# A change to a kernel

A Trainium2 kernel in raw Bass. Each change is traced through the code before it is run; then its result is given, and at the end why.

## The inputs

From the reference program:

~~~python
D_MODEL = 1024
BATCH = 1
SEQ = 1024
DEPTH = 1
DEC_BATCH = 8
DEC_SEQ = 1
PAST_LEN = 4096
PAGE_SIZE = 128
R_HEADS = 8
R_HEAD = 64
D_R = R_HEADS * R_HEAD
W_LORA = 64
A_LORA = 64
D_SHIFT = 3 * D_R + W_LORA + A_LORA
RWKV_SPLITS = (D_R, 2 * D_R, 3 * D_R, 3 * D_R + W_LORA)
RWKV_GN_EPS = 64e-5
N_HEADS = 8
N_KV = 2
HEAD_DIM = 64
D_N = N_HEADS * HEAD_DIM
D_KV = N_KV * HEAD_DIM
CMP_LEN = 32
CMP_STRIDE = 16
CMP_RATIO = CMP_LEN // CMP_STRIDE
SEL_BLOCK = 64
SEL_RATIO = SEL_BLOCK // CMP_STRIDE
N_SELECT = 16
WINDOW = 512
Q_BLOCK = 128
N_BRANCH = 3
P_DIM = 256
NORM_EPS = 1e-6
IN_SIZES = (D_SHIFT, D_R, D_N, D_KV, D_KV, D_KV, D_KV, D_KV, D_KV, N_BRANCH * N_HEADS, D_N, 2 * D_MODEL)
IN_SPLITS = tuple(int(c) for c in np.cumsum(IN_SIZES)[:-1])
D_IN = sum(IN_SIZES)
kernel_name = 'hybrid_rwkv7_nsa_decode_step'
~~~

The reference program's inputs, by name, type and shape:

~~~text
x_prompt: float32 [1, 1024, 1024]
x_sample: float32 [8, 1, 1024]
cache_k_cmp: float32 [1, 320, 128, 2, 64]
cache_v_cmp: float32 [1, 320, 128, 2, 64]
cache_k_sel: float32 [1, 320, 128, 2, 64]
cache_v_sel: float32 [1, 320, 128, 2, 64]
cache_k_win: float32 [1, 8, 512, 2, 64]
cache_v_win: float32 [1, 8, 512, 2, 64]
state_wkv: float32 [1, 8, 8, 64, 64]
state_shift: float32 [1, 8, 1664]
page_table: int32 [8, 32]
p_prompt: float32 [1, 1, 1024, 256]
p_sample: float32 [1, 8, 1, 256]
norm_g: float32 [1, 1024]
w_in: float32 [1, 1024, 6040]
rwkv_mu: float32 [1, 1664]
rwkv_w0: float32 [1, 512]
rwkv_wB: float32 [1, 64, 512]
rwkv_a0: float32 [1, 512]
rwkv_aB: float32 [1, 64, 512]
rwkv_k_k: float32 [1, 512]
rwkv_k_a: float32 [1, 512]
rwkv_r_k: float32 [1, 8, 64]
rwkv_ln_w: float32 [1, 512]
rwkv_ln_b: float32 [1, 512]
cmp_w1: float32 [1, 2, 2, 16, 64, 64]
cmp_b1: float32 [1, 2, 64]
cmp_w2: float32 [1, 2, 64, 64]
proj_r: float32 [1, 512, 1024]
proj_n: float32 [1, 512, 1024]
w_out: float32 [1, 1024, 1024]
w_pe: float32 [1, 256, 1024]
pe_norm_g: float32 [1, 1024]
w_pg: float32 [1, 1024, 1024]
final_norm_g: float32 [1024]
~~~

## The kernel

This version passes the check below. Parts that the changes do not touch are left out, as marked.

~~~python
from contextlib import ExitStack
import concourse.bass as bass
from concourse import mybir
F32 = mybir.dt.float32
I32 = mybir.dt.int32
ALU = mybir.AluOpType
ACT = mybir.ActivationFunctionType
AX = mybir.AxisListType
P = 128
D = 1024
KC = D // P
NP = 1024
NB = 8
NT = NP // P
TT = NP + NB
CG = TT // 3
HD = 64
# ... lines 18 to 23 left out
KVW = 6 * 128 + 24
# ... lines 25 to 32 left out
V_NG, V_MU, V_W0, V_A0, V_KK, V_KA, V_RK, V_LW, V_LB, V_B1 = 0, 8, 21, 25, 29, 33, 37, 41, 45, 49
# ... lines 34 to 36 left out
class Order:
    def __init__(self, eng, sem):
        self.eng, self.sem, self.n = eng, sem, 0
    def __call__(self, ins):
        self.n += 1
        ins.then_inc(self.sem, 1)
        self.eng.wait_ge(self.sem, self.n)
        return ins
class Stage(ExitStack):
    def __init__(self, nc):
        super().__init__()
        self.nc, self.sems = nc, []
    def sem(self, name):
        self.sems.append(self.nc.alloc_semaphore(name))
        return self.sems[-1]
    def __exit__(self, *exc):
        done = super().__exit__(*exc)
        if self.sems and exc[0] is None:
            self.nc.clear_and_free_semaphores(self.sems)
            self.nc.all_engine_barrier()
        return done
class Stores:
    def __init__(self, sem):
        self.sem, self.n = sem, 0
# ... lines 61 to 65 left out
def bc(ap, axis, n):
    a = ap.unsqueeze(axis)
    shape = list(a.shape)
    shape[axis] = n
    return a.broadcast_to(shape)
def sample_step(nc, k, x, o, ctx):
# ... lines 72 to 91 stand in the diff
    def turn(pe):
        for a in range(6):
            last = nc.tensor.transpose(k.ps[0:4 * NB, 4 + a // 4, (a % 4) * P:(a % 4 + 1) * P],
                                       k.svT[:, a, :, :].rearrange("p b q -> p (b q)"), k.ident[:])
        last.then_inc(vt_ps, 1)
    def copy(act):
        act.wait_ge(vt_ps, 1)
        nc.scalar.activation(vt[:, 0:4, :], k.ps[0:4 * NB, 4, :].rearrange("p (a n) -> p a n", n=P), ACT.Copy).then_inc(vt_o, 1)
# ... lines 100 to 106 stand in the diff
        order = Order(dve, od)
        def over_v(a):
            return bc(v[:, a, :], 1, HD)
        def over_k(ap):
# ... lines 111 to 126 stand in the diff
        order(nc.vector.tensor_tensor(sq[:], out[:], out[:], ALU.mult))
        order(nc.vector.tensor_reduce(var[:], sq[:], AX.X, ALU.add))
        nc.vector.tensor_scalar(var[:], var[:], 1.0 / HD, GN_EPS, ALU.mult, ALU.add).then_inc(sqd, 1)
        dve.wait_ge(root, 1)
        order(nc.vector.reciprocal(var[:], var[:]))
        order(nc.vector.scalar_tensor_tensor(out=out[:], in0=out[:], scalar=var[:, 0:1], in1=lw[:], op0=ALU.mult,
# ... lines 133 to 138 stand in the diff
            src = k.ps[h, 6, 0:NR].rearrange("p (b t q) -> p q t b", b=NB, q=2)
            order(nc.vector.tensor_tensor(k.bon_s[h], src[:, q], k.bon_s[h], ALU.add))
        order(nc.vector.tensor_tensor(k.zgr[:, :, NP:TT], k.bon_s[:], k.zgr[:, :, NP:TT], ALU.mult))
    def root_(act):
        act.wait_ge(sqd, 1)
        nc.scalar.activation(var[:], var[:], ACT.Sqrt).then_inc(root, 1)
    def turn_back(pe):
        pe.wait_ge(dupd, 2)
# ... lines 147 to 164 stand in the diff
        def _(sp):
# ... lines 166 to 185 stand in the diff
                    u = 2 * i + h
                    if u >= 4:
                        pe.wait_ge(out_a, u - 3)
                    for c in range(KC):
                        if i == 0 and h == 0:
                            pe.wait_ge(in_w[c], 16)
# ... lines 192 to 218 stand in the diff
    r, c = p[:, None] % HD, np.arange(HD)[None, :]
    t = {"ident": np.eye(P), "ident2": (r == c), "upper1": (r < c) & (r // 2 == c // 2), "lower": c < r}
    t["level_mask"] = np.stack([(r // (2 * b) == c // (2 * b)) & (r // b % 2 == 1) & (c // b % 2 == 0)
                                for b in (1,) + LEVELS], 1)
    t["gmask"] = np.concatenate([r <= c, r < c], 1)
    t["chunk_mask"] = np.broadcast_to(np.arange(HT) % HD != 0, (P, HT))
    slopes = 2.0 ** (-np.arange(1, 9.0))
    dist = p[:, None] - (np.arange(W_SEL)[None] - (NP - P))
    sel = np.where(dist >= 0, dist, BIG)
    dist = p[:, None] - (np.arange(W_WIN)[None] - 512)
    win = np.where((dist >= 0) & (dist <= 512), dist, BIG)
    dist = p[:, None] - 16 * (np.arange(W_CMP)[None] - 8 * (NT - 1)) - 15.5
    cmp = np.where(dist >= 15.5, dist, BIG)
    t["dist"] = np.concatenate([sel, win, cmp], 1)
    head_slope = slopes[np.arange(NPAIR)[None] + 4 * (p[:, None] // HD)]
    t["q_scale"] = -HD ** -0.5 / head_slope
    t["q_unscale"] = head_slope
    t["seen"] = (p >= 31)[:, None]
    q, r = np.arange(NROW), np.arange(8.0)
    pages = np.arange(NPAGE)[:, None, None]
# ... lines 239 to 256 left out
PAGE_TABLES = ("page_of", "mod8")
# ... lines 258 to 260 left out
def project_input(nc, k, x, o):
    ring, w_ring = 4, 4
    order = ([(n, g) for g in range(3) for n in range(Z_FIRST)] + [(n, g) for n in range(Z_FIRST, ZT) for g in range(3)])
    place = {ng: u for u, ng in enumerate(order)}
    done_at = [1 + max(place[n, g] for g in range(3)) for n in range(ZT)]
    with Stage(nc) as ctx:
        def sb(name, shape):
            return ctx.enter_context(nc.sbuf_tensor(name, shape, F32))
        rows = sb("vec_rows", [NV, P])
        xt, sq = sb("x_tok", [P, NT + 1, D]), sb("x_sq", [P, D])
        ss, sd, eps = sb("x_ss", [P, NT + 1]), sb("x_sd", [P, NT + 1]), sb("x_eps", [P, 1])
# ... lines 272 to 280 left out
        squared, rooted, rs_done, normed, turned, out_a, out_v = (ctx.sem(n) for n in (
# ... lines 282 to 284 left out
        summed, copied = ctx.sem("z_summed"), ctx.sem("z_copied")
        saved, last_t, last_o = ctx.sem("z_saved"), ctx.sem("z_last_turned"), ctx.sem("z_last_copied")
        diffed, mixed, lora_in = ctx.sem("z_diffed"), ctx.sem("z_mixed"), ctx.sem("tanh_done")
        block = ctx.enter_context(nc.Block())
# ... lines 289 to 339 left out
        def _(pool):
            nc.gpsimd.memset(rows[:], 0.0).then_inc(zeroed, 1)
            nc.gpsimd.memset(k.ident[:], 0.0).then_inc(zeroed, 1)
            nc.gpsimd.memset(k.bdones[:], 0.0).then_inc(zeroed, 1)
            nc.gpsimd.memset(eps[:], NORM_EPS).then_inc(zeroed, 1)
            nc.gpsimd.memset(k.ones[:], 1.0).then_inc(zeroed, 1)
            pool.wait_ge(zeroed, 5)
            nc.gpsimd.affine_select(out=k.ident[:], in_=k.ident[:], compare_op=ALU.not_equal, fill=1.0, base=0,
                                    pattern=[[-1, P]], channel_multiplier=1).then_inc(eye_made, 1)
            pool.wait_ge(st_o, 1)
            for n, t in enumerate(Z_TILES):
                if n >= ring:
                    pool.wait_ge(mixed, n - ring + 1)
                pool.wait_ge(copied, done_at[n])
                s = d[:, n % ring, :]
                nc.gpsimd.tensor_scalar(s[:, 0:1], k.zT[:, t, 0:1], -1.0, None, ALU.mult).then_inc(diffed, 1)
                nc.gpsimd.tensor_tensor(s[:, 1:NP], k.zT[:, t, 0:NP - 1], k.zT[:, t, 1:NP], ALU.subtract).then_inc(diffed, 1)
                nc.gpsimd.tensor_tensor(s[:, NP:TT], st[:, t, :], k.zT[:, t, NP:TT], ALU.subtract).then_inc(diffed, 1)
        @block.tensor
        def _(pe):
            def turn(i):
                pe.wait_ge(normed, i + 1)
                m = tokens(i)
                for b in range(2):
                    if i > 2:
                        pe.wait_ge(out_v if b else out_a, 1 if i == 3 else i)
# ... lines 366 to 369 left out
                    last.then_inc(turned, 1)
            def product(u):
# ... lines 372 to 375 left out
                pe.wait_ge(out_a, last_tile + 1)
                pe.wait_ge(out_v, last_tile + 1)
                if u >= 6:
                    pe.wait_ge(copied, u - 5)
# ... lines 380 to 385 left out
            nc.tensor.transpose(k.ps[:, 0, 0:NV], rows[:], k.ident[0:NV, 0:NV]).then_inc(vec_t, 1)
# ... lines 387 to 389 left out
            for u in range(len(order)):
# ... lines 391 to 393 left out
                if u == NT:
                    pe.wait_ge(in_st, 16)
                    pe.wait_ge(out_v, NT + 1)
# ... lines 397 to 493 left out
NU = 2 * NPAIR
# ... lines 495 to 507 left out
    for first, width in side_columns(i // 3)[i % 3]:
# ... lines 509 to 518 left out
    before = early + sum(SIDE_FIRST) + (m - 1) * sum(SIDE_SLOTS)
    n = before + sum((SIDE_LAST if m == NU else SIDE_SLOTS)[:slot])
    return SIDE_TOTAL if m == NU and slot == len(SIDE_LAST) else n
def rwkv_prompt(nc, k, x, o):
    with Stage(nc) as ctx:
        w, s = Named(), Named()
        def sb(name, shape):
            return ctx.enter_context(nc.sbuf_tensor(name, shape, F32))
# ... lines 527 to 537 left out
        w.V, w.B, w.K = (sb(f"rw_{n}", [P, 2, 4, HD]) for n in ("V", "B", "K"))
        w.X, w.XT, w.T1 = (sb(f"rw_{n}", [P, 8, HD]) for n in ("X", "XT", "T1"))
# ... lines 540 to 548 left out
        (s.sgw, s.sga, s.ksqd, s.eid, s.end, s.endsd, s.exd, s.sqd, s.rnroot, s.rsroot) = (ctx.sem(f"rw_{n}_done") for n in (
            "sig_w", "sig_a", "k_squared", "ei", "en", "ends", "ex", "o_squared", "k_root", "o_root"))
        (s.a_out, s.v_out, s.b_out, s.k_out, s.y_out, s.xt_out, s.wq_out, s.o_out, s.side_out) = (
            ctx.sem(f"rw_{n}_out") for n in ("a", "v", "b", "k", "y", "xt", "wq", "o", "side"))
# ... lines 553 to 560 left out
        block = ctx.enter_context(nc.Block())
# ... lines 562 to 589 left out
        def _(sp):
            w_rows = x.w_in[0].rearrange("(c p) n -> p c n", p=P)
            for i in range(2, SIDE_TILES):
                sp.wait_ge(s.side, 3 * (i - 1))
                load_side(sp, w.side, k.in_side, w_rows, i)
            sp.wait_ge(s.st_out, NPAIR)
            k.stores(sp.dma_start(o.p_wkv[0, 0].rearrange("h v n -> v h n"), k.wkv[:]))
            k.stores.wait(sp)
# ... lines 598 to 887 left out
        def _(act):
            copied = [0]
# ... lines 890 to 947 left out
            def turned(dst, bank):
# ... lines 949 to 1085 left out
        def _(dve):
# ... lines 1087 to 1131 left out
            def centre(m):
# ... lines 1133 to 1135 left out
                nc.vector.tensor_tensor(w.xc[:], w.oT[:, m % 2, :], k.ps[:, 5, :], ALU.subtract).then_inc(s.cent, 1)
# ... lines 1137 to 1195 left out
            for m in range(NU):
# ... lines 1197 to 1214 left out
                nc.vector.tensor_tensor(w.XT[:], gu[:, :, 1, :], bc(k.tab["upper1"][:], 1, 8), ALU.mult).then_inc(s.xu, 1)
# ... lines 1216 to 1220 left out
                nc.vector.tensor_tensor(w.X[:], w.X[:], idb, ALU.add).then_inc(s.x_out, 1)
# ... lines 1222 to 1292 left out
                                          ).then_inc(s.st_out, 1)
                if m + 2 < NU:
                    k_scale(m + 2)
            centre(NU - 1)
            var_eps(NU - 1)
            o_recip(NU - 1)
# ... lines 1299 to 1360 stand in the diff
        for kv in range(2):
            for u in range(2):
                sp.dma_start(w1[half * HD:(half + 1) * HD, kv, :, u, :],
                             x.cmp_w1[0, kv, u].rearrange("j d e -> d j e")).then_inc(sem, 16)
                n += 1
    sp.dma_start(w2[:], x.cmp_w2[0].rearrange("k e f -> e k f")).then_inc(sem, 16)
# ... lines 1367 to 1415 stand in the diff
class PromptPlan:
    def __init__(self):
        self.N = 4 * NT
        self.steps, self.last_step = [], []
        for n in range(self.N):
            i = AT_ORDER[n % NT]
            full, rest = [], []
            for br, w in ((1, self.width(n, 1)), (2, self.width(n, 2)), (0, NCMP)):
                for lo in range(0, w, 512):
                    part = (n, br, lo, min(512, w - lo), lo + 512 >= w)
                    (full if part[3] == 512 else rest).append(part)
            packed = []
            for part in rest:
# ... lines 1429 to 1467 left out
        for (n, br, g), m in self.freed.items():
            first = min(s for s, parts in enumerate(self.steps) for part in parts if part[0] == n and part[1] == br)
            assert m is None or where["T", self.last_piece[m]] < where["S", first], (n, br, g, m)
    def turns(self, s, queue, waiting, ready):
# ... lines 1472 to 1475 left out
        self.events += [("V", pc) for pc in waiting] + [("T", pc) for pc in now]
# ... lines 1477 to 1499 left out
def attend_prompt(nc, k, x, o):
    plan = PromptPlan()
    NPT = AT_SLOTS
    with Stage(nc) as ctx:
        def sb(name, shape):
            return ctx.enter_context(nc.sbuf_tensor(name, shape, F32))
# ... lines 1506 to 1509 left out
        scored, masked, expd, capped, coef, scaled, pt_ps, pt_a, pt_v, pvd, gatedo = (ctx.sem(n) for n in (
# ... lines 1511 to 1513 left out
        block = ctx.enter_context(nc.Block())
# ... lines 1515 to 1530 left out
        def _(sp):
            sp.dma_start(k.xn_dram, k.xnT[:]).then_inc(xn_out, 16)
            w1 = k.cw1[:].rearrange("p a j u e -> p (a j u e)").rearrange("p (j d u e) -> p j d u e", j=16, d=2, u=2)
            assert load_block_weights(sp, x, w1, 0, in_w1) == BLOCK_DMAS
            store_tokens(sp, k, x, o)
            k.stores.wait(sp)
            sp.wait_ge(xn_out, 16)
            sp.wait_ge(in_w1, 16 * BLOCK_DMAS)
        @block.tensor
        def _(pe):
# ... lines 1541 to 1553 left out
            def turn(pc):
# ... lines 1555 to 1563 left out
                last.then_inc(pt_ps, 1)
# ... lines 1565 to 1585 left out
        def copied(pc):
# ... lines 1587 to 1618 left out
        def _(dve):
            exped = [0]
            def mask(s):
                dve.wait_ge(scored, s + 1)
                at = 0
                for n, br, lo, w, final in plan.steps[s]:
# ... lines 1625 to 1627 left out
                    dist = k.dist_sel if br == 1 else k.dist_near
# ... lines 1629 to 1672 left out
        def _(pool):
            for n in range(plan.N):
                j, i = n // NT, AT_ORDER[n % NT]
                pool.wait_ge(coef, n + 1)
                for br in (1, 2, 0):
                    for g in range(2):
                        at, gate = column(n, br, g), 8 * br + 4 * g + j
                        every = region(n, br, g, 0, plan.width(n, br))
                        nc.gpsimd.tensor_scalar(every, every, ls[:, at:at + 1], k.gates[:, i, gate:gate + 1], ALU.mult,
                                                ALU.mult).then_inc(scaled, 1)
CHUNK_TABLES = ("cmp_bias",)
LATER_TABLES = ("dup8", "slot_no", "block_pos", "slot_of", "own_row", "win_bias", "unit_of")
NPAGE = 32
PAST = 4096
NSLOT = 15
NROW = NSLOT * 8
# ... lines 1689 to 1700 left out
def compress_sample(nc, k, x):
    ring, units = 4, [(kv, q) for kv in range(2) for q in range(NB // 2)]
    with Stage(nc) as ctx:
        def sb(name, shape, dt=F32):
            return ctx.enter_context(nc.sbuf_tensor(name, shape, dt))
        w1 = [k.cw1[:].rearrange("p a j u e -> p (a j u e)").rearrange("p (j d u e) -> p j d u e", j=16, d=2, u=2),
              sb("cmp_w1v", [P, 16, 2, 2, HD])]
        w2 = k.cw2
# ... lines 1709 to 1713 left out
        first, hid = sb("s_first", [HD, 1 + 4 * 256]), sb("s_hid", [HD, 1 + 4 * 256])
        kcT = sb("s_kcT", [P, 2, 256])
        in_tab, in_later, in_w, in_xn = (ctx.sem(n) for n in ("in_tab", "in_later_tabs", "in_cmp_w1v", "in_xnT"))
        in_c = [ctx.sem(f"in_chunks{n}") for n in range(ring)]
        zeroed, qz, tr, conv, fd, hd, sd, w2p, w2o, scd, sco = (ctx.sem(n) for n in (
            "sc_zeroed", "q_spread", "c_turned",
            "c_conv", "c_first", "c_hidden", "c_silu", "c_w2", "c_w2_out", "c_scored", "c_scores_out"))
        block = ctx.enter_context(nc.Block())
        rows = [c[0].rearrange("n (q j) g d -> (n q) (j g d)", j=16) for c in (x.cache_k_cmp, x.cache_v_cmp)]
        NU = len(units)
# ... lines 1724 to 1728 left out
        def _(sp):
            for n in CHUNK_TABLES:
                sp.dma_start(k.tab[n][:], x.tab[n]).then_inc(in_tab, 16)
            sp.wait_ge(tr, 4)
            assert load_block_weights(sp, x, w1[1], 1, in_w) == BLOCK_DMAS
            for n in LATER_TABLES:
                sp.dma_start(k.tab[n][:], x.tab[n]).then_inc(in_later, 16)
            sp.wait_ge(conv, NU - 1)
            sp.dma_start(k.xnT[:], k.xn_dram).then_inc(in_xn, 16)
            sp.wait_ge(tr, 4 * NU)
            mg_rows = x.w_in[0].rearrange("(c p) n -> p c n", p=P)
            for n in range(2):
                sp.dma_start(spare[:, n * D:(n + 1) * D].rearrange("p (c n) -> p c n", n=P),
                             mg_rows[:, :, OFF_MGR + n * P:OFF_MGR + (n + 1) * P]).then_inc(k.in_mg[n], 16)
            sp.wait_ge(in_later, 16 * len(LATER_TABLES))
            sp.wait_ge(in_xn, 16)
        @block.gpsimd
        def _(pool):
            nc.gpsimd.memset(first[:, 0:1], 0.0).then_inc(zeroed, 1)
            nc.gpsimd.memset(hid[:, 1024:1025], 0.0).then_inc(zeroed, 1)
            nc.gpsimd.memset(k.qbd[:], 0.0).then_inc(zeroed, 1)
            n = 0
            for kv, q in units:
                for m in range(4):
                    if n >= ring:
                        pool.wait_ge(tr, n - ring + 1)
                    b, hf = 2 * q + m // 2, m % 2
                    pool.indirect_dma_start(out=raw[n % ring].rearrange("p q b -> p (q b)"), out_offset=None, in_=rows[kv],
                                            in_offset=bass.IndirectOffsetOnAxis(ap=k.chunk_idx[:, hf, b:b + 1], axis=0)
                                            ).then_inc(in_c[n % ring], 16)
                    n += 1
        @block.tensor
        def _(pe):
            def convolve(v, part):
                kv, s, dh = units[v][0], v % 2, part // 2
# ... lines 1764 to 1770 left out
            def project(v):
                kv, s = units[v][0], v % 2
# ... lines 1773 to 1814 left out
        def _(act):
            def second_out(v):
                kv, q = units[v]
# ... lines 1818 to 1826 left out
            for v in range(NU):
                kv = units[v][0]
# ... lines 1829 to 1833 left out
                nc.scalar.activation(by_block(first[:, 1:1025]), conv_out(slice(0, HD), v % 2), ACT.Identity,
                                     bias=k.vec[0:HD, V_B1 + kv:V_B1 + kv + 1]).then_inc(fd, 1)
# ... lines 1836 to 1839 left out
        def _(dve):
# ... lines 1841 to 1844 left out
            def turn(v):
# ... lines 1846 to 1878 left out
class MergeGates:
    def __init__(self, nc, k, x, ctx, banks, place):
        self.nc, self.k, self.banks, self.w, self.in_w = nc, k, banks, place, k.in_mg
        self.summed, self.copied = ctx.sem("mg_summed"), ctx.sem("mg_sigmoid")
        self.rows = x.w_in[0].rearrange("(c p) n -> p c n", p=P)
        self.at, self.out = 0, 0
    def load(self, sp, n):
# ... lines 1886 to 1932 left out
def attend_sample(nc, k, x):
    NBG, NBLK, HB = 2 * NB, 64, 32
    with Stage(nc) as ctx:
        def sb(name, shape):
            return ctx.enter_context(nc.sbuf_tensor(name, shape, F32))
# ... lines 1938 to 1943 left out
        kT = [kT01[:, 0], kT01[:, 1], kT23[:, 0], kT23[:, 1]]
        kwT = [kT01[:, 0, 0:4], kT01[:, 0, 4:8], kT01[:, 1, 0:4], kT01[:, 1, 4:8]]
        prob, probT = sb("sel_prob", [P, 8, P]), sb("sel_probT", [P, 8, P])
        dist, slope = sb("sel_dist", [P, 8, P]), sb("slope_of", [P, NBG, HB])
# ... lines 1948 to 1965 left out
        od, c_lowd, c_turned, c_dgd, c_spread, c_shift, c_exp, c_sums = (ctx.sem(n) for n in (
            "chain_order", "c_low_done", "c_low_turned", "c_diag_done", "c_low_spread", "c_shifted", "c_exped", "c_sums_ps"))
        w_lowd, w_turned, w_dgd, w_spread, w_shift, w_exp, w_sums, w_done = (ctx.sem(n) for n in (
            "w_low_done", "w_low_turned", "w_diag_done", "w_low_spread", "w_shifted", "w_exped", "w_sums_ps", "w_normed"))
        pgd, pt_, dupd, dupr, rowt, rowo, rowc, sp_, idx_ok, distd = (ctx.sem(n) for n in (
            "pg_done", "pg_turned", "pages_dup", "rows_of_pages", "slots_done", "slots_turned", "slots_copied", "slots_spread", "sel_idx_ok",
            "sel_dist_done"))
# ... lines 1973 to 1977 left out
        summed, turned = ctx.sem("s_units_summed"), ctx.sem("s_units_turned")
        mg = MergeGates(nc, k, x, ctx, (6, 7), place[:, 2 * D:4 * D].rearrange("p (r c n) -> p r c n", r=2, n=P))
        block = ctx.enter_context(nc.Block())
# ... lines 1981 to 1985 left out
        def _(sp):
            sp.dma_start(kw, x.cache_k_win[0].rearrange("b (p r) g d -> p b (r g d)", r=4)).then_inc(in_kw, 16)
            sp.dma_start(tie, x.tab["tie_mask"]).then_inc(in_t, 16)
            sp.wait_ge(zeroed, 4)
            sp.dma_start(dist[0:NBG], x.tab["sel_dist"].rearrange("n (r q) -> n r q", q=P)).then_inc(in_d, 16)
            sp.dma_start(slope[0:NBG], x.tab["slope_of"].rearrange("n (u l) -> n u l", l=HB)).then_inc(in_d, 16)
            for dst, at in ((ring_k, 2 * P), (ring_v[0], 3 * P)):
                sp.dma_start(dst[NROW:P, :, 0:P], bc(k.row_s[:, at:at + P], 1, 4)).then_inc(in_own, 16)
            sp.dma_start(vw, x.cache_v_win[0].rearrange("b (p r) g d -> p b (r g d)", r=4)).then_inc(in_vw, 16)
            for n in range(2, 4):
                mg.load(sp, n)
            sp.wait_ge(wpv, 1)
            sp.wait_ge(in_own, 32)
            sp.dma_start(ring_v[1][NROW:P], ring_v[0][NROW:P]).then_inc(in_own1, 16)
            for n in range(4, KC):
                mg.load(sp, n)
            sp.wait_ge(ktr, 32)
            for u in range(2):
                load_merge_pair(sp, k, x, u)
# ... lines 2005 to 2246 left out
            nc.vector.tensor_scalar(k.sel_idx[:], k.ps[0:NROW, 2, P:P + NBG], k.tab["mod8"][0:NROW, 0:1], None,
                                    ALU.add).then_inc(idx_ok, 1)
# ... lines 2249 to 2317 left out
        summed, copied, added, gated, sigd, joined, s_made, tx_made, tz_made = (ctx.sem(n) for n in (
            "m_summed", "m_copied", "m_added", "m_gated", "m_sigmoid", "m_joined", "m_operands", "m_input_sums", "m_branch_sums"))
        block = ctx.enter_context(nc.Block())
# ... lines 2321 to 2360 left out
        def _(sp):
            for u in range(2, MERGE_UNITS):
                sp.wait_ge(summed, 14 * (last_round(u - 2) + 1))
                load_merge_pair(sp, k, x, u)
                if u == GATE_UNITS + 1:
                    sp.wait_ge(summed, 14 * GATE_UNITS)
                    sp.dma_start(k.w_out[:], x.w_out[0].rearrange("(c p) n -> p c n", p=P)).then_inc(in_wo, 16)
            sp.wait_ge(in_wo, 16)
# ... lines 2369 to 2504 left out
        def _(pool):
            for r in range(GATE_UNITS + 1, MERGE_ROUNDS, 2):
                u, n = unit_of(r)
                for b, (j, h) in enumerate(((0, 0), (1, 1), (0, 1), (1, 0))):
                    for i in range(2):
                        f = u % 4 + 4 * j
                        pool.wait_ge(gated, 8 * (r - GATE_UNITS) + 2 * b + i + 1)
                        to = k.mT[:, f, columns(i, h)]
                        nc.gpsimd.tensor_tensor(to, to, gate_block(f, i, h), ALU.add).then_inc(joined, 1)
def finish_tokens(nc, k, x, o):
    Q, LO, NPR = D // 4, NP - 24, NT // 2
    BA, BB, BCC = (0, 1), 2, 3
    with Stage(nc) as ctx:
        def sb(name, shape):
            return ctx.enter_context(nc.sbuf_tensor(name, shape, F32))
# ... lines 2520 to 2547 left out
        block = ctx.enter_context(nc.Block())
# ... lines 2549 to 2602 left out
        def _(pe):
            def product(name, u):
                left, right, bank, first = factors(name, u)
# ... lines 2606 to 2665 left out
            def turn(p):
# ... lines 2667 to 2768 left out
        def _(act):
            def turned(v):
# ... lines 2771 to 2796 left out
            def square_y(p, j, half, ready, count):
                v, first = 2 * p + j, half == 1
# ... lines 2799 to 2874 left out
        def _(dve):
            def operand_sums(u):
# ... lines 2877 to 2888 left out
                nc.vector.tensor_tensor(to[3], part(0, 1, p), to[1], ALU.subtract).then_inc(s_made, 1)
# ... lines 2890 to 2910 left out
            def gated(p, half, n):
# ... lines 2912 to 2933 left out
            def weight_sums(w, n, done):
                if n:
                    dve.wait_ge(done, n)
                to, one, other = ((wot[:, 0], w[:, 0:4, cols(1)], w[:, 0:4, cols(0)]), (wot[:, 1], w[:, 4:8, cols(1)], wot[:, 0]),
                                  (w[:, 0:4, cols(1)], w[:, 4:8, cols(1)], w[:, 0:4, cols(1)]),
                                  (wot[:, 2], w[:, 4:8, cols(0)], wot[:, 1]))[n]
                nc.vector.tensor_tensor(to, one, other, ALU.subtract).then_inc(done, 1)
            dve.wait_ge(zeroed, 4)
            for t in range(4):
                rows = slice(32 * t, 32 * (t + 1))
                nc.vector.tensor_copy(quad[rows, :].rearrange("p (a n) -> p a n", n=32), bc(k.ident[rows, rows], 1, 4)).then_inc(made, 1)
# ... lines 2945 to 2951 left out
            for p in range(NPR):
# ... lines 2953 to 2966 left out
                if p == 0:
                    for c in range(2):
                        for hf in range(2):
                            dve.wait_ge(p_t, 2 * c + hf + 1)
                            nc.vector.tensor_copy(pT[:, c, hf * 512:(hf + 1) * 512], k.ps[:, 4 + 2 * c + hf, :]).then_inc(p_o, 1)
                    dve.wait_ge(sht_ps, 1)
                    nc.vector.tensor_copy(pT[:, :, NP:TT], k.ps[:, 1, 256:256 + 2 * NB].rearrange("p (a b) -> p a b", b=NB)).then_inc(p_o, 1)
# ... lines 2974 to 3013 left out
def hybrid_trunk(nc, tables, ins, outs):
    x, o = Named(), Named()
    x.tab = tables
# ... lines 3017 to 3022 left out
     o.p_shift, o.sk_cmp, o.sv_cmp, o.sk_sel, o.sv_sel, o.sk_win, o.sv_win, o.s_wkv, o.s_shift) = outs
    with ExitStack() as ctx:
        k = Named()
        k.tab = {}
        def sb(name, shape, dt=F32):
            return ctx.enter_context(nc.sbuf_tensor(name, shape, dt))
        k.stores = Stores(ctx.enter_context(nc.semaphore("stored")))
# ... lines 3030 to 3034 left out
        k.ps = ctx.enter_context(nc.psum_tensor("ps", [P, 8, 512], F32))
        k.ident = sb("ident", [P, P])
# ... lines 3037 to 3040 left out
        k.vec = sb("vec", [P, NV])
        k.omka = sb("omka", [P, NPAIR])
        early = ctx.enter_context(ExitStack())
        def sb(name, shape):
            return early.enter_context(nc.sbuf_tensor(name, shape, F32))
# ... lines 3046 to 3052 left out
        k.tab["seen"], k.tab["q_unscale"] = sb("seen", [P, 1]), sb("q_unscale", [P, NPAIR])
        k.zgr, k.zgn, k.qT = zT[:, 0:4, :], zT[:, 4:8, :], zT[:, 8:12, :]
        with ExitStack() as rw:
            for n in RW_TABLES:
                k.tab[n] = rw.enter_context(nc.sbuf_tensor(n, list(x.tab[n].shape), F32))
            k.lora = rw.enter_context(nc.sbuf_tensor("rw_lora", [P, DR], F32))
            k.side_w = rw.enter_context(nc.sbuf_tensor("rw_side_w", [P, 2, KC, P], F32))
            k.last_rows = rw.enter_context(nc.sbuf_tensor("last_rows", [NB + 1, ZT * P], F32))
            project_input(nc, k, x, o)
            rwkv_prompt(nc, k, x, o)
        k.gate_s = sb("gate_s", [NB, 24])
        k.row_s = sb("row_s", [NB, 6 * P])
        k.rowT_s = sb("rowT_s", [P, 4, NB])
        k.q_s = sb("q_s", [P, NPAIR, NB])
        k.pages_i, k.chunk_idx = (early.enter_context(nc.sbuf_tensor(n, shape, I32)) for n, shape in (
            ("pages_i", [NB, NPAGE]), ("chunk_idx", [P, 2, NB])))
        k.pages, k.tab["mod8"] = sb("pages_f", [NB, NPAGE]), sb("mod8", [P, 2])
        cmp_w = ExitStack()
        k.cw1 = cmp_w.enter_context(nc.sbuf_tensor("cmp_w1", [P, 2, 16, 2, HD], F32, side="right"))
        k.cw2 = cmp_w.enter_context(nc.sbuf_tensor("cmp_w2", [HD, 2, HD], F32, side="right"))
        with ExitStack() as pr:
            def psb(name, shape):
                return pr.enter_context(nc.sbuf_tensor(name, shape, F32))
# ... lines 3076 to 3088 stand in the diff
                return sa.enter_context(nc.sbuf_tensor(name, shape, dt))
            for n in CHUNK_TABLES + LATER_TABLES:
                k.tab[n] = ssb(n, list(x.tab[n].shape))
            k.qbd = ssb("qbd", [P, NB, 8])
            k.s_cmp, k.s_win, k.n_win = ssb("s_cmp", [P, 2, NQ]), ssb("s_win", [P, 4, NQ]), ssb("n_win", [NB, NQ])
            q_place = zT[:, 8:12, :].rearrange("p a t -> p (a t)")
# ... lines 3095 to 3098 left out
            k.mT = ctx.enter_context(nc.sbuf_tensor("mT", [P, KC, TT], F32, side="right"))
            k.ring_k = ctx.enter_context(nc.sbuf_tensor("ring_k", [P, 4, 8 * P], F32, side="right"))
# ... lines 3101 to 3103 left out
        k.w_out = ctx.enter_context(nc.sbuf_tensor("w_out", [P, KC, D], F32, side="right"))
# ... lines 3105 to 3140 left out
~~~

## The check

Each version is built for the chip and then run in the instruction-level simulator with its race detector on. The run must end, and the outputs must be finite and agree with the reference within bounds. A version can fail by a data race, a semaphore race, a deadlock, NaN or inf, wrong values, a read of memory that it has not written, or a refusal by the build. The simulator fills memory that was never written with NaN and refuses most reads of bytes that still belong to an earlier tile.

## Change 1, to the kernel above

~~~diff
--- before.py
+++ after.py
@@ -72,20 +72,21 @@
     NR = NB * 8
     def sb(name, shape):
         return ctx.enter_context(nc.sbuf_tensor(name, shape, F32))
-    S, T = sb("s_state", [NR, HD, HD]), sb("s_term", [NR, HD, HD])
-    vt = sb("s_vec_t", [4 * NB, 6, P])
+    state = sb("s_state", [2 * NR, HD, HD])
+    S, T = state[0:NR], state[NR:2 * NR]
+    vt = k.kvtok[0:4 * NB, NT, 0:6 * P].rearrange("p (a n) -> p a n", n=P)
     v = sb("s_vec", [NR, 6, HD])
     lw, lb = sb("s_lw", [NR, HD]), sb("s_lb", [NR, HD])
     sa, out, dup = sb("s_sa", [NR, HD]), sb("s_out", [NR, HD]), sb("s_dup", [NR, 2, HD])
     mean, var, sq = sb("s_mean", [NR, 1]), sb("s_var", [NR, 1]), sb("s_sq", [NR, HD])
-    in_s, vt_ps, vt_o, v_out, v_in, od, sqd, root, dps, dupd, dvd = (ctx.sem(n) for n in (
-        "in_state", "sv_turned", "sv_copied", "sv_stored", "sv_loaded", "rs_order", "rs_sq", "rs_root", "rs_turned",
+    in_s, vt_ps, vt_o, v_out, v_in, od, oj, sqd, root, dps, dupd, dvd = (ctx.sem(n) for n in (
+        "in_state", "sv_turned", "sv_copied", "sv_stored", "sv_loaded", "rs_order", "rs_join_order", "rs_sq", "rs_root", "rs_turned",
         "rs_dup", "rs_dve"))
     scratch = nc.dram_tensor("sample_vectors", [6, 4 * NB, P], F32, kind="Internal").ap()
     R, W, K, V, KK, BA = range(6)
     one = Named()
     def load(sp):
-        sp.dma_start(S[:], x.state_wkv[0].rearrange("b h i j -> (b h) i j")).then_inc(in_s, 16)
+        sp.dma_start(S, x.state_wkv[0].rearrange("b h i j -> (b h) i j")).then_inc(in_s, 16)
         for b in range(NB):
             for dst, src in ((lw, x.rwkv_ln_w), (lb, x.rwkv_ln_b)):
                 sp.dma_start(dst[b * 8:(b + 1) * 8, :], src[0].rearrange("(h n) -> h n", n=HD)).then_inc(in_s, 16)
@@ -100,7 +101,7 @@
         nc.scalar.activation(vt[:, 4:6, :], k.ps[0:4 * NB, 5, 0:256].rearrange("p (a n) -> p a n", n=P), ACT.Copy).then_inc(vt_o, 1)
     def spread(sp):
         sp.wait_ge(vt_o, 2)
-        sp.dma_start(scratch.rearrange("a q n -> q a n"), vt[:]).then_inc(v_out, 16)
+        sp.dma_start(scratch.rearrange("a q n -> q a n"), vt).then_inc(v_out, 16)
         sp.wait_ge(v_out, 16)
         sp.dma_start(v[:], scratch.rearrange("a q (h n) -> (q h) a n", n=HD)).then_inc(v_in, 16)
     def compute(dve):
@@ -111,16 +112,16 @@
             return bc(ap, 2, HD)
         dve.wait_ge(v_in, 16)
         dve.wait_ge(in_s, 17 * 16)
-        order(nc.vector.tensor_tensor(T[:], S[:], over_v(KK), ALU.mult))
-        order(nc.vector.tensor_reduce(sa[:], T[:], AX.X, ALU.add))
-        order(nc.vector.tensor_tensor(S[:], S[:], over_v(W), ALU.mult))
-        order(nc.vector.tensor_tensor(T[:], over_k(sa[:]), over_v(BA), ALU.mult))
-        order(nc.vector.tensor_tensor(S[:], S[:], T[:], ALU.subtract))
-        order(nc.vector.tensor_tensor(T[:], over_k(v[:, V, :]), over_v(K), ALU.mult))
-        nc.vector.tensor_tensor(S[:], S[:], T[:], ALU.add).then_inc(dvd, 1)
+        order(nc.vector.tensor_tensor(T, S, over_v(KK), ALU.mult))
+        order(nc.vector.tensor_reduce(sa[:], T, AX.X, ALU.add))
+        order(nc.vector.tensor_tensor(S, S, over_v(W), ALU.mult))
+        order(nc.vector.tensor_tensor(T, over_k(sa[:]), over_v(BA), ALU.mult))
+        order(nc.vector.tensor_tensor(S, S, T, ALU.subtract))
+        order(nc.vector.tensor_tensor(T, over_k(v[:, V, :]), over_v(K), ALU.mult))
+        nc.vector.tensor_tensor(S, S, T, ALU.add).then_inc(dvd, 1)
         dve.wait_ge(dvd, 1)
-        order(nc.vector.tensor_tensor(T[:], S[:], over_v(R), ALU.mult))
-        order(nc.vector.tensor_reduce(out[:], T[:], AX.X, ALU.add))
+        order(nc.vector.tensor_tensor(T, S, over_v(R), ALU.mult))
+        order(nc.vector.tensor_reduce(out[:], T, AX.X, ALU.add))
         order(nc.vector.tensor_reduce(mean[:], out[:], AX.X, ALU.add))
         order(nc.vector.tensor_scalar(mean[:], mean[:], 1.0 / HD, None, ALU.mult))
         order(nc.vector.tensor_scalar(out[:], out[:], mean[:, 0:1], None, ALU.subtract))
@@ -133,6 +134,8 @@
                                              op1=ALU.mult))
         for n in range(2):
             nc.vector.tensor_tensor(dup[:, n, :], out[:], lb[:], ALU.add).then_inc(dupd, 1)
+    def join(dve):
+        order = Order(dve, oj)
         dve.wait_ge(dps, 1)
         for q in range(2):
             h = slice(q * HD, (q + 1) * HD)
@@ -147,18 +150,28 @@
         nc.tensor.transpose(k.ps[:, 6, 0:NR], dup[:].rearrange("p a n -> p (a n)"), k.ident[0:NR, 0:NR]).then_inc(dps, 1)
     def store(sp):
         sp.wait_ge(dvd, 1)
-        k.stores(sp.dma_start(o.s_wkv[0].rearrange("b h i j -> (b h) i j"), S[:]))
-    one.load, one.turn, one.copy, one.spread, one.compute = load, turn, copy, spread, compute
+        k.stores(sp.dma_start(o.s_wkv[0].rearrange("b h i j -> (b h) i j"), S))
+    one.load, one.turn, one.copy, one.spread, one.compute, one.join = load, turn, copy, spread, compute, join
+    one.copied, one.stored = vt_o, v_out
     one.root, one.turn_back, one.store = root_, turn_back, store
     return one
 def project_tokens(nc, k, x, o):
-    half, quarter = KVW // 2, KVW // 4
+    half, quarter, nch = KVW // 2, KVW // 4, NP // 16
+    slots = (0, 1, 2, 4)
     with Stage(nc) as ctx:
         w = ctx.enter_context(nc.sbuf_tensor("w_kv", [P, KC, KVW], F32))
+        pages_t = ctx.enter_context(nc.sbuf_tensor("pages_t", [NPAGE, NB], F32))
+        first = ctx.enter_context(nc.sbuf_tensor("p_first", [HD, 2, 2, NCMP], F32))
+        hid = ctx.enter_context(nc.sbuf_tensor("p_hid", [HD, 2, 2, NCMP], F32))
         in_w = [ctx.sem(f"in_wkv{c}") for c in range(KC)]
         summed = ctx.sem("kv_summed")
-        out_a = ctx.sem("kv_by_act")
+        out_a, turned, rows_a = ctx.sem("kv_by_act"), ctx.sem("rows_turned"), ctx.sem("rows_by_act")
         in_cw, in_dist, in_page = ctx.sem("in_cmp_w"), ctx.sem("in_dist"), ctx.sem("in_page_tabs")
+        paged, pt_ps, ix_ps, rt_ps, gated, rest = (ctx.sem(n) for n in (
+            "pages_float", "pages_turned", "pages_spread", "row_s_turned", "gates", "small_rows"))
+        conv, fd, hd_, sd, outp, od = (ctx.sem(n) for n in (
+            "cmp_conv", "cmp_first", "cmp_hidden", "cmp_silu", "cmp_out_ps", "cmp_out"))
+        w1, w2 = k.cw1, k.cw2
         one = sample_step(nc, k, x, o, ctx)
         block = ctx.enter_context(nc.Block())
         @block.sync
@@ -166,20 +179,28 @@
             for c in range(KC):
                 sp.dma_start(w[:, c, :], x.w_in[0, c * P:(c + 1) * P, OFF_KV:OFF_KV + KVW]).then_inc(in_w[c], 16)
             one.load(sp)
-            sp.dma_start(k.dist_sel, x.tab["dist"][:, 0:W_SEL]).then_inc(in_dist, 16)
-            sp.dma_start(k.dist_near[:], x.tab["dist"][:, W_SEL:]).then_inc(in_dist, 16)
             sp.dma_start(k.pages_i[:], x.page_table).then_inc(in_page, 16)
             for n in PAGE_TABLES:
                 sp.dma_start(k.tab[n][:], x.tab[n]).then_inc(in_page, 16)
+            sp.dma_start(k.dist_sel, x.tab["dist"][:, 0:W_SEL]).then_inc(in_dist, 16)
+            sp.dma_start(k.dist_near[:], x.tab["dist"][:, W_SEL:]).then_inc(in_dist, 16)
             one.spread(sp)
-            assert load_cmp_weights(sp, x, k.cw1, k.cw2, in_cw) == CMP_DMAS
+            assert load_cmp_weights(sp, x, w1, w2, in_cw) == CMP_DMAS
             one.store(sp)
             k.stores.wait(sp)
-            sp.wait_ge(in_cw, 16 * CMP_DMAS)
             sp.wait_ge(in_dist, 32)
-            sp.wait_ge(in_page, 16 * (1 + len(PAGE_TABLES)))
         @block.tensor
         def _(pe):
+            def turn_rows(i):
+                pe.wait_ge(out_a, 2 * i + 2)
+                if i >= 2:
+                    pe.wait_ge(rows_a, i - 1)
+                else:
+                    pe.wait_ge(one.copied, 2)
+                for n in range(4):
+                    last = nc.tensor.transpose(k.ps[:, 4 + i % 2, n * P:(n + 1) * P],
+                                               k.kvtok[:, i, slots[n] * P:(slots[n] + 1) * P], k.ident[:])
+                last.then_inc(turned, 1)
             one.turn(pe)
             for i in range(NT):
                 for h in range(2):
@@ -192,27 +213,104 @@
                         last = nc.tensor.matmul(k.ps[:, u % 4, 0:half], k.xnT[:, c, i * P:(i + 1) * P],
                                                 w[:, c, h * half:(h + 1) * half], start=(c == 0), stop=(c == KC - 1))
                     last.then_inc(summed, 1)
+                if i:
+                    turn_rows(i - 1)
+                if i == 4:
+                    pe.wait_ge(paged, 1)
+                    nc.tensor.transpose(k.ps[0:NPAGE, 6, 0:NB], k.pages[:], k.ident[0:NB, 0:NB]).then_inc(pt_ps, 1)
+                if i == 6:
+                    pe.wait_ge(paged, 2)
+                    pe.wait_ge(in_page, 16 * (1 + len(PAGE_TABLES)))
+                    for hf in range(2):
+                        last = nc.tensor.matmul(k.ps[:, 6, 16 + hf * NB:16 + (hf + 1) * NB], k.tab["page_of"][:, hf, :], pages_t[:],
+                                                start=True, stop=True)
+                    last.then_inc(ix_ps, 1)
             for c in range(KC):
                 for t in range(4):
                     last = nc.tensor.matmul(k.ps[32 * t:32 * t + NB, 7, 0:quarter], k.xnT[:, c, NP:TT],
                                             w[:, c, t * quarter:(t + 1) * quarter], start=(c == 0), stop=(c == KC - 1))
             last.then_inc(summed, 1)
+            turn_rows(NT - 1)
+            pe.wait_ge(rest, 2)
             one.turn_back(pe)
+            pe.wait_ge(rows_a, NT)
+            pe.wait_ge(in_cw, 16 * CMP_DMAS)
+            for kv in range(2):
+                for j in range(16):
+                    for g in range(2):
+                        h = slice(g * HD, (g + 1) * HD)
+                        last = nc.tensor.matmul(k.ps[:, g, kv * nch:(kv + 1) * nch],
+                                                w1[h, kv, j, :, :].rearrange("p u e -> p (u e)"),
+                                                k.kT[h, kv, j:NP:16], start=(j == 0), stop=(j == 15))
+            last.then_inc(conv, 1)
+            pe.wait_ge(out_a, 2 * NT + 4)
+            for n in range(4):
+                last = nc.tensor.transpose(k.ps[:, 4, n * NB:(n + 1) * NB],
+                                           k.kvtok[0:NB, NT, slots[n] * P:(slots[n] + 1) * P], k.ident[0:NB, 0:NB])
+            last.then_inc(rt_ps, 1)
+            pe.wait_ge(sd, 1)
+            for g in range(2):
+                h = slice(g * HD, (g + 1) * HD)
+                nc.tensor.matmul(k.ps[h, 2, 0:NCMP], w2[:, 0, :], hid[:, 0, g, :], start=True, stop=True)
+                last = nc.tensor.matmul(k.ps[0:NCMP, 3, g * HD:(g + 1) * HD], hid[:, 1, g, :], w2[:, 1, :],
+                                        start=True, stop=True)
+            last.then_inc(outp, 1)
         @block.scalar
         def _(act):
+            def rows_out(i):
+                act.wait_ge(turned, i + 1)
+                nc.scalar.activation(k.kT[:, :, i * P:(i + 1) * P], k.ps[:, 4 + i % 2, :].rearrange("p (a n) -> p a n", n=P),
+                                     ACT.Copy).then_inc(rows_a, 1)
             one.copy(act)
             for u in range(2 * NT):
                 i, h = u // 2, u % 2
                 act.wait_ge(summed, u + 1)
                 nc.scalar.activation(k.kvtok[:, i, h * half:(h + 1) * half], k.ps[:, u % 4, 0:half], ACT.Copy).then_inc(out_a, 1)
+                if h and i:
+                    rows_out(i - 1)
+                if u == 13:
+                    one.root(act)
+            rows_out(NT - 1)
             act.wait_ge(summed, 2 * NT + 1)
+            act.wait_ge(one.stored, 16)
             for t in range(4):
                 nc.scalar.activation(k.kvtok[0:NB, NT, t * quarter:(t + 1) * quarter], k.ps[32 * t:32 * t + NB, 7, 0:quarter],
                                      ACT.Copy).then_inc(out_a, 1)
-            one.root(act)
+            act.wait_ge(out_a, 2 * NT + 4)
+            nc.scalar.activation(k.gates[:], k.kvtok[:, 0:NT, 6 * P:KVW], ACT.Sigmoid).then_inc(gated, 1)
+            nc.scalar.activation(k.gate_s[:], k.kvtok[0:NB, NT, 6 * P:KVW], ACT.Sigmoid).then_inc(gated, 1)
+            act.wait_ge(conv, 1)
+            for kv in range(2):
+                nc.scalar.activation(first[:, kv, :, :], k.ps[0:HD, 0:2, kv * nch:kv * nch + NCMP], ACT.Identity,
+                                     bias=k.vec[0:HD, V_B1 + kv:V_B1 + kv + 1]).then_inc(fd, 1)
+            act.wait_ge(hd_, 2)
+            nc.scalar.activation(hid[:], hid[:], ACT.Silu).then_inc(sd, 1)
+            nc.scalar.activation(k.row_s[:], k.kvtok[0:NB, NT, 0:6 * P], ACT.Copy).then_inc(gated, 1)
+            act.wait_ge(outp, 1)
+            nc.scalar.activation(k.kcT[:], k.ps[:, 2, 0:NCMP], ACT.Copy).then_inc(od, 1)
+            nc.scalar.activation(k.vc[:], k.ps[0:NCMP, 3, 0:P], ACT.Copy).then_inc(od, 1)
         @block.vector
         def _(dve):
+            nc.vector.tensor_tensor(k.q_s[:], k.qT[:, :, NP:TT], bc(k.tab["q_unscale"][:], 2, NB), ALU.mult).then_inc(rest, 1)
             one.compute(dve)
+            dve.wait_ge(in_page, 16 * (1 + len(PAGE_TABLES)))
+            nc.vector.tensor_copy(k.pages[:], k.pages_i[:]).then_inc(paged, 1)
+            dve.wait_ge(pt_ps, 1)
+            nc.vector.tensor_copy(pages_t[:], k.ps[0:NPAGE, 6, 0:NB]).then_inc(paged, 1)
+            dve.wait_ge(ix_ps, 1)
+            for hf in range(2):
+                last = nc.vector.tensor_scalar(k.chunk_idx[:, hf, :], k.ps[:, 6, 16 + hf * NB:16 + (hf + 1) * NB], 8.0,
+                                               k.tab["mod8"][:, 0:1], ALU.mult, ALU.add)
+            last.then_inc(rest, 1)
+            one.join(dve)
+            dve.wait_ge(gated, 1)
+            nc.vector.tensor_scalar(k.gates[:, 0, 0:8], k.gates[:, 0, 0:8], k.tab["seen"][:, 0:1], None, ALU.mult).then_inc(rest, 1)
+            dve.wait_ge(fd, 2)
+            for kv in range(2):
+                nc.vector.tensor_tensor(hid[:, kv, :, :], k.ps[HD:P, 0:2, kv * nch + 1:(kv + 1) * nch],
+                                        first[:, kv, :, :], ALU.add).then_inc(hd_, 1)
+            dve.wait_ge(rt_ps, 1)
+            nc.vector.tensor_copy(k.rowT_s[:], k.ps[:, 4, 0:4 * NB].rearrange("p (a b) -> p a b", b=NB)).then_inc(rest, 1)
 def shape_tables():
     import numpy as np
     p = np.arange(P)
@@ -1299,62 +1397,6 @@
             o_normed(NU - 1)
             o_scaled(NU - 1)
             o_gated(NU - 1)
-def turn_rows(nc, k):
-    slots = (0, 1, 2, 4)
-    with Stage(nc) as ctx:
-        turned, out_a, out_v, gated = ctx.sem("rows_turned"), ctx.sem("rows_by_act"), ctx.sem("rows_by_dve"), ctx.sem("gates")
-        paged, pt_ps, ix_ps = ctx.sem("pages_float"), ctx.sem("pages_turned"), ctx.sem("pages_spread")
-        pages_t = ctx.enter_context(nc.sbuf_tensor("pages_t", [NPAGE, NB], F32))
-        block = ctx.enter_context(nc.Block())
-        @block.tensor
-        def _(pe):
-            for u in range(8):
-                n, h = u // 2, u % 2
-                if u >= 4:
-                    pe.wait_ge(out_v if u % 2 else out_a, (u - 4) // 2 + 1)
-                for i in range(4):
-                    last = nc.tensor.transpose(k.ps[:, u % 4, i * P:(i + 1) * P],
-                                               k.kvtok[:, 4 * h + i, slots[n] * P:(slots[n] + 1) * P], k.ident[:])
-                last.then_inc(turned, 1)
-                if u == 1:
-                    pe.wait_ge(paged, 1)
-                    nc.tensor.transpose(k.ps[0:NPAGE, 5, 0:NB], k.pages[:], k.ident[0:NB, 0:NB]).then_inc(pt_ps, 1)
-                if u == 4:
-                    pe.wait_ge(paged, 2)
-                    for hf in range(2):
-                        last = nc.tensor.matmul(k.ps[:, 6, hf * NB:(hf + 1) * NB], k.tab["page_of"][:, hf, :], pages_t[:],
-                                                start=True, stop=True)
-                    last.then_inc(ix_ps, 1)
-            for n in range(4):
-                last = nc.tensor.transpose(k.ps[:, 4, n * NB:(n + 1) * NB],
-                                           k.kvtok[0:NB, NT, slots[n] * P:(slots[n] + 1) * P], k.ident[0:NB, 0:NB])
-            last.then_inc(turned, 1)
-        @block.scalar
-        def _(act):
-            for u in range(0, 8, 2):
-                act.wait_ge(turned, u + 1)
-                nc.scalar.activation(k.kT[:, u // 2, 0:512], k.ps[:, u % 4, :], ACT.Copy).then_inc(out_a, 1)
-            nc.scalar.activation(k.gates[:], k.kvtok[:, 0:NT, 6 * P:KVW], ACT.Sigmoid).then_inc(gated, 1)
-            nc.scalar.activation(k.gate_s[:], k.kvtok[0:NB, NT, 6 * P:KVW], ACT.Sigmoid).then_inc(gated, 1)
-            nc.scalar.activation(k.row_s[:], k.kvtok[0:NB, NT, 0:6 * P], ACT.Copy).then_inc(gated, 1)
-        @block.vector
-        def _(dve):
-            nc.vector.tensor_copy(k.pages[:], k.pages_i[:]).then_inc(paged, 1)
-            for u in range(1, 8, 2):
-                dve.wait_ge(turned, u + 1)
-                nc.vector.tensor_copy(k.kT[:, u // 2, 512:1024], k.ps[:, u % 4, :]).then_inc(out_v, 1)
-                if u == 1:
-                    dve.wait_ge(pt_ps, 1)
-                    nc.vector.tensor_copy(pages_t[:], k.ps[0:NPAGE, 5, 0:NB]).then_inc(paged, 1)
-            dve.wait_ge(ix_ps, 1)
-            for hf in range(2):
-                nc.vector.tensor_scalar(k.chunk_idx[:, hf, :], k.ps[:, 6, hf * NB:(hf + 1) * NB], 8.0, k.tab["mod8"][:, 0:1],
-                                        ALU.mult, ALU.add).then_inc(out_v, 1)
-            dve.wait_ge(turned, 9)
-            nc.vector.tensor_copy(k.rowT_s[:], k.ps[:, 4, 0:4 * NB].rearrange("p (a b) -> p a b", b=NB)).then_inc(out_v, 1)
-            nc.vector.tensor_tensor(k.q_s[:], k.qT[:, :, NP:TT], bc(k.tab["q_unscale"][:], 2, NB), ALU.mult).then_inc(out_v, 1)
-            dve.wait_ge(gated, 1)
-            nc.vector.tensor_scalar(k.gates[:, 0, 0:8], k.gates[:, 0, 0:8], k.tab["seen"][:, 0:1], None, ALU.mult).then_inc(out_v, 1)
 def load_cmp_weights(sp, x, w1, w2, sem):
     n = 0
     for half in range(2):
@@ -1367,49 +1409,6 @@
     return n + 1
 CMP_DMAS = 9
 NCMP = NP // 16 - 1
-def compress_prompt(nc, k, x):
-    nch = NP // 16
-    with Stage(nc) as ctx:
-        w1, w2 = k.cw1, k.cw2
-        first = ctx.enter_context(nc.sbuf_tensor("p_first", [HD, 2, 2, NCMP], F32))
-        hid = ctx.enter_context(nc.sbuf_tensor("p_hid", [HD, 2, 2, NCMP], F32))
-        conv, fd, hd_, sd, outp, od = (ctx.sem(n) for n in (
-            "cmp_conv", "cmp_first", "cmp_hidden", "cmp_silu", "cmp_out_ps", "cmp_out"))
-        block = ctx.enter_context(nc.Block())
-        @block.tensor
-        def _(pe):
-            for kv in range(2):
-                for j in range(16):
-                    for g in range(2):
-                        h = slice(g * HD, (g + 1) * HD)
-                        last = nc.tensor.matmul(k.ps[:, g, kv * nch:(kv + 1) * nch],
-                                                w1[h, kv, j, :, :].rearrange("p u e -> p (u e)"),
-                                                k.kT[h, kv, j:NP:16], start=(j == 0), stop=(j == 15))
-            last.then_inc(conv, 1)
-            pe.wait_ge(sd, 1)
-            for g in range(2):
-                h = slice(g * HD, (g + 1) * HD)
-                nc.tensor.matmul(k.ps[h, 2, 0:NCMP], w2[:, 0, :], hid[:, 0, g, :], start=True, stop=True)
-                last = nc.tensor.matmul(k.ps[0:NCMP, 3, g * HD:(g + 1) * HD], hid[:, 1, g, :], w2[:, 1, :],
-                                        start=True, stop=True)
-            last.then_inc(outp, 1)
-        @block.scalar
-        def _(act):
-            act.wait_ge(conv, 1)
-            for kv in range(2):
-                nc.scalar.activation(first[:, kv, :, :], k.ps[0:HD, 0:2, kv * nch:kv * nch + NCMP], ACT.Identity,
-                                     bias=k.vec[0:HD, V_B1 + kv:V_B1 + kv + 1]).then_inc(fd, 1)
-            act.wait_ge(hd_, 2)
-            nc.scalar.activation(hid[:], hid[:], ACT.Silu).then_inc(sd, 1)
-            act.wait_ge(outp, 1)
-            nc.scalar.activation(k.kcT[:], k.ps[:, 2, 0:NCMP], ACT.Copy).then_inc(od, 1)
-            nc.scalar.activation(k.vc[:], k.ps[0:NCMP, 3, 0:P], ACT.Copy).then_inc(od, 1)
-        @block.vector
-        def _(dve):
-            dve.wait_ge(fd, 2)
-            for kv in range(2):
-                nc.vector.tensor_tensor(hid[:, kv, :, :], k.ps[HD:P, 0:2, kv * nch + 1:(kv + 1) * nch],
-                                        first[:, kv, :, :], ALU.add).then_inc(hd_, 1)
 W_SEL, W_WIN, W_CMP = NP, 640, 120
 AT_RING, AT_LEAD, AT_GROUP, AT_SLOTS = 6912, 4, 4, 5
 AT_ORDER = (0, 4, 7, 1, 6, 2, 5, 3)
@@ -3076,13 +3075,11 @@
             k.kvtok = psb("kvtok", [P, NT + 1, KVW])
             k.tab["page_of"] = psb("page_of", list(x.tab["page_of"].shape))
             k.dist_sel, k.dist_near = zT[:, 12, 0:W_SEL], psb("dist_near", [P, W_WIN + W_CMP])
-            project_tokens(nc, k, x, o)
             k.kT = psb("kT", [P, 4, NP])
             k.kcT = psb("kcT", [P, NCMP])
             k.vc = psb("vc", [NCMP, P])
             k.gates = psb("gates", [P, NT, 24])
-            turn_rows(nc, k)
-            compress_prompt(nc, k, x)
+            project_tokens(nc, k, x, o)
             attend_prompt(nc, k, x, o)
         with ExitStack() as sa:
             def ssb(name, shape, dt=F32):
~~~

### Trace

1. The diff, in order:
- `sample_step`: S and T become partitions 0:64 and 64:128 of one `state` [128, 64, 64]. `vt` moves into `k.kvtok[0:32, NT, 0:768]`. Semaphore `oj` is added.
- `load`, `spread` and `store` use the new views.
- `compute`: every S/T operand is a new view. The tail that joins the result becomes `join`, with its own Order.
- `project_tokens`: adds `pages_t`, `first`, `hid` and the semaphores of two former stages. The page-table loads move earlier and some end waits go.
- PE: adds `turn_rows` (banks 4, 5), page products (bank 6), convolution (banks 0, 1), small transposes (bank 4) and second products (banks 2, 3).
- ACT: adds `rows_out`, moves `one.root` to u == 13, and adds gates and compression outputs.
- DVE: adds `q_s`, pages, chunk indices, `join`, gates, hidden sums and `rowT_s`.
- `turn_rows` and `compress_prompt` are removed as stages. `kT`, `kcT`, `vc` and `gates` are allocated before the call.

2. New operands of `compute`. NR = 8 * 8 = 64, so `S = state[0:64]` starts at partition 0 and `T = state[64:128]` at partition 64. `tensor_tensor(T, S, over_v(KK), ALU.mult)` has inputs S and v, both at partition 0, and only its output is at 64. The reduce into `sa` has one input. `tensor_tensor(T, over_k(sa[:]), over_v(BA), ALU.mult)` again has both inputs at 0.

3. Does any instruction read both halves? `order(nc.vector.tensor_tensor(S, S, T, ALU.subtract))` has in0 at SBUF partition 0 and in1 at SBUF partition 64. `nc.vector.tensor_tensor(S, S, T, ALU.add).then_inc(dvd, 1)` is the same. The Trainium skill, page "VectorE: DVE Perf Modes", states that the compiler back end compares the start partitions of the SBUF inputs of `tensor_tensor`, among others, and refuses the instruction with NCC_IBIR297 when they differ. Before the change both tensors started at partition 0. Both instructions now meet that refusal. Their waits do not matter to a check of operands.

4. `vt` in `kvtok`. Writer: ACT `copy`, two increments of `vt_o`. Reader: the store to `scratch`, behind `wait_ge(vt_o, 2)`, adding 16 to `v_out`. The later writers are the four copies into `kvtok[0:NB, NT, ...]`, placed after `act.wait_ge(one.stored, 16)`, and `stored` is `v_out`. The 16 means all data of the store has been read, so the reuse is ordered.

5. PE loop, first trips. i = 0 runs u = 0, 1 and gives `summed` 2. i = 1 gives 4, then `turn_rows(0)` waits `out_a` 2 and `one.copied` 2, which covers the ACT reads of banks 4 and 5 by `copy`. For i = 2, `turn_rows(1)` uses bank 5 under the same wait. `turn_rows(2)` waits `rows_a` 1, so bank 4 has been emptied. Last, `turn_rows(7)` waits `rows_a` 6, the copy of i = 5 out of bank 5. The banks rotate correctly.

6. PE middle trip i = 4. Products u = 8, 9 bring `summed` to 10. `turn_rows(3)` waits `out_a` 8 and `rows_a` 2, both reachable. Then comes `pe.wait_ge(paged, 1)`. Who raises it? The DVE copy into `k.pages`, placed after the whole of `one.compute(dve)`.

7. Inside `compute` stands `dve.wait_ge(root, 1)`. `root` is raised by `root_` on ACT, now called at `if u == 13: one.root(act)`. ACT reaches that after `act.wait_ge(summed, u + 1)` with u = 13, that is `summed` >= 14. At u = 10 it already needs 11. PE holds at `summed` = 10 until `paged` is 1. So PE waits for DVE (`paged`), DVE for ACT (`root`), and ACT for PE (`summed`). No other line raises `paged`, `root` or `summed`, which makes this a closed cycle on every schedule, should the kernel ever run.

8. Bank 6. The page transpose writes 0:8 and is read by DVE before `paged` 2. PE waits for 2 before it writes columns 16:32. `turn_back` writes 0:64 after `rest` 2, which the `q_s` operation and the last chunk-index operation supply. In-order DVE completion covers the first chunk-index operation. No overlap is left.

9. Convolution. `pe.wait_ge(rows_a, NT)` stands before the reads of `kT`. All ACT copies out of banks 0 to 3 precede `rows_out(7)` in the ACT FIFO, so the banks are free. For kv = 1, `start` clears bits in banks 0 and 1 only after the kv = 0 groups have ended, so no sum is lost. `in_cw` is waited to 16 * 9 before `w1` is read.

10. Second products and the small rows. `hid` is written by DVE under `fd` 2, then by ACT under `hd_` 2, and read by PE under `sd` 1. The hidden sum reads PSUM at 64:128 and SBUF `first` at 0, so only one input lies in SBUF and the rule of step 3 does not apply. Bank 4 is rewritten after `rows_a` 8 and read after `rt_ps` 1. `row_s` and the gates read `kvtok` after `out_a` 20, the total of 16 + 4.

11. Space. Separate S and T cost 16 KiB each per partition; `state` costs 16 KiB for both, and `vt` gives back 3 KiB. `kT` adds 16 KiB while `w_kv` is live. Growth is small, and the total cannot be formed from the printed lines.

12. Weighing. Two faults hold on every schedule: the mismatched SBUF starts of step 3, and the cycle of steps 6 and 7. The first is met while the kernel is built and the second only once its instructions execute. The forecast is a refusal by the build over `tensor_tensor(S, S, T, ...)`. Should that rule not be applied, the run would stop with PE at `paged`.

Verdict before the run: the build refuses it (chance of passing: 3 in 100).

### Result

The version deadlocked.

~~~text
DeadlockException: Deadlock detected!
simulate(): machine quiescent with 64 timeline(s) still parked — deadlock:
  core 0 I-8119: parked on SemWait { wait: SyncWait { sync_type: semaphore, id: 125, ant_name: Some("pages_float"), wait_mode: sem_ge_imm, wait_value: Some(1), wait_reg: None }, receive_overhead_ns: 29 }
  core 0 I-8347: parked on SemWait { wait: SyncWait { sync_type: semaphore, id: 118, ant_name: Some("kv_summed"), wait_mode: sem_ge_imm, wait_value: Some(11), wait_reg: None }, receive_overhead_ns: 8 }
[cut]
~~~

## Trying a fix

Steps 6 and 7 found it: I-8119 waits for `pages_float` 1 (PE at i == 4), and I-8347 for `kv_summed` 11 (ACT at u = 10). The page copy must precede `one.compute(dve)`, leaving `one.root` at u == 13. Step 3's forecast refusal did not occur in this check.

~~~diff
--- before.py
+++ after.py
@@ -293,7 +293,7 @@
         def _(dve):
             nc.vector.tensor_tensor(k.q_s[:], k.qT[:, :, NP:TT], bc(k.tab["q_unscale"][:], 2, NB), ALU.mult).then_inc(rest, 1)
-            one.compute(dve)
             dve.wait_ge(in_page, 16 * (1 + len(PAGE_TABLES)))
             nc.vector.tensor_copy(k.pages[:], k.pages_i[:]).then_inc(paged, 1)
+            one.compute(dve)
             dve.wait_ge(pt_ps, 1)
             nc.vector.tensor_copy(pages_t[:], k.ps[0:NPAGE, 6, 0:NB]).then_inc(paged, 1)
~~~

`in_page` depends only on loads that SP issues before `one.spread`, so `paged` 1 needs neither ACT nor PE. At i == 6, PE raises `summed` to 14 and runs `turn_rows(5)` before waiting for `paged` 2; ACT can therefore reach `one.root`, and DVE can finish `compute` and copy `pages_t`. No count or space changes. The remaining risk is a later race, likely in the bank 6 reuse or left-out lines, that the deadlock hid. Chance of passing: 85 in 100.

The patched version passed the check.

The run confirms that the patched version ends within the check's bounds; it was not run on a chip. The patch cures the cycle and keeps the merged stage, with `one.root` still at `u == 13`. It gives up only the freedom of `compute` to start before the page loads counted by `in_page` have landed. The later race that the forecast named as the remaining risk did not appear in this check. The forecast's "must precede" is too strong: by the code, the PE wait for `paged` 1 and its transpose could instead stand at `i == 6`, after `turn_rows(5)`, and the cycle would be gone too (not run).

## Why change 1 failed

The rule comes from the code: a wait can end only if the line that raises its count can be reached without passing that same wait. Before the change, PE's product loop held no wait on DVE, and its wait for `dupd` stood after every `summed` increment. `one.root(act)` stood after ACT's last wait for `summed`, and the page copy and the PE products that depend on it stood in a later stage. The same increments would not be raised on a chip either, so a run there would hang too.

The trace in hindsight. Steps 6 and 7 found the cycle with the right numbers. Step 7's "No other line raises `paged`, `root` or `summed`" is too wide: the DVE copy into `pages_t` also raises `paged`, and the later PE products also raise `summed`. Those lines stand behind the same blocked waits, so the cycle holds.

Step 3 and the ranking in step 12 went wrong. They assumed that this check applies the NCC_IBIR297 refusal to `nc.vector.tensor_tensor(S, S, T, ALU.add)`, and so placed a refusal before the deadlock. The skill page ascribes that refusal to the compiler back end. The failing version was built and simulated, and the patched version passes with both instructions' inputs still at partitions 0 and 64.

Step 3 also left the page's hang rule untested. By that rule a Vector instruction that comes after a wait on the mismatched one is not exposed to it. Here `order(...)` waits after the subtract and `dve.wait_ge(dvd, 1)` after the add. The printed code already gave a deadlock certain on every schedule, while the refusal rested on the page alone.

To carry over. When a change adds or moves a wait, or a line that raises its count, as in merging stages into one block, follow that wait through the other engines' program order, with semaphore counts, until it is met or returns to its start. Do not rank a refusal that a page ascribes to the compiler back end above a cycle that the code proves, unless the check is known to apply that refusal.
